# A change to a kernel

A Trainium2 kernel in raw Bass. Each change is traced through the code before it is run; then its result is given, and at the end why.

## The inputs

From the reference program:

~~~python
D_MODEL = 1024
BATCH = 1
SEQ = 512
DEPTH = 1
CHUNK = 64
EPS = 1e-6
A_HEADS = 8
A_KV_HEADS = 2
A_HEAD_DIM = 64
A_GROUP = A_HEADS // A_KV_HEADS
A_WINDOW = 128
A_WINDOW_CHUNKS = A_WINDOW // CHUNK
REL_BUCKETS = 32
REL_MAX_DIST = 128
B_HEADS = 4
B_KEY_DIM = 128
B_VAL_DIM = 128
B_CONV = 4
B_CONV_CH = 2 * B_HEADS * B_KEY_DIM + B_HEADS * B_VAL_DIM
MEM_LEN = 256
X_HEADS = 4
X_HEAD_DIM = 128
N_GROUPS = 4
EXPERTS_PER_GROUP = 8
N_EXPERTS = N_GROUPS * EXPERTS_PER_GROUP
TOP_K_IN_GROUP = 2
D_EXPERT = 256
IN_SIZES = (A_HEADS * A_HEAD_DIM, A_KV_HEADS * A_HEAD_DIM, A_KV_HEADS * A_HEAD_DIM,
            B_HEADS * B_KEY_DIM, B_HEADS * B_KEY_DIM, B_HEADS * B_VAL_DIM, B_HEADS * B_VAL_DIM,
            B_HEADS, B_HEADS, D_MODEL, D_MODEL)
IN_COLS = sum(IN_SIZES)
kernel_name = "hybrid_swa_gdn_hmoe_block"
~~~

The reference program's inputs, by name, type and shape:

~~~text
x: float32 [1, 512, 1024]
mem: float32 [1, 256, 1024]
rel_bias_table: float32 [32, 8]
norm_mix_g: float32 [1, 1024]
w_in: float32 [1, 1024, 4872]
a_sink: float32 [1, 8]
b_conv_w: float32 [1, 4, 1536]
b_A_log: float32 [1, 4]
b_dt_bias: float32 [1, 4]
b_norm_g: float32 [1, 128]
w_up_a: float32 [1, 512, 1024]
w_up_b: float32 [1, 512, 1024]
w_out: float32 [1, 1024, 1024]
norm_x_g: float32 [1, 1024]
norm_mem_g: float32 [1, 1024]
w_cq: float32 [1, 1024, 512]
w_ck: float32 [1, 1024, 512]
w_cv: float32 [1, 1024, 512]
w_co: float32 [1, 512, 1024]
norm_ffn_g: float32 [1, 1024]
w_group_router: float32 [1, 1024, 4]
b_group_router: float32 [1, 4]
w_expert_router: float32 [1, 1024, 32]
b_expert_router: float32 [1, 32]
w_exp_gate: float32 [1, 32, 1024, 256]
w_exp_up: float32 [1, 32, 1024, 256]
w_exp_down: float32 [1, 32, 256, 1024]
norm_final_g: float32 [1024]
~~~

## The kernel

This version passes the check below. Parts that the changes do not touch are left out, as marked.

~~~python
import itertools
from contextlib import ExitStack
import numpy as np
import concourse.bass as bass
from concourse import mybir
F32 = mybir.dt.float32
F32R = mybir.dt.float32r
I32 = mybir.dt.int32
ALU = mybir.AluOpType
ACT = mybir.ActivationFunctionType
AX = mybir.AxisListType.X
P = 128
T = 512
NT = T // P
# ... lines 15 to 17 left out
A_HEADS, A_DIM, WIN = 8, 64, 64
A_KEYS = 3 * WIN
BIAS_W = 192
B_HEADS = 4
X_HEADS = 4
MEM = 256
NM = MEM // P
# ... lines 25 to 38 left out
CHUNK_W = 2048
# ... lines 40 to 47 left out
C_AQ, C_AK, C_BQ, C_BZ, C_AB, C_GA, C_GB = 0, 512, 768, 2304, 2816, 2824, 3848
K_ID, K_INCL, K_STRICT, K_ONES, K_M1T, K_LEVEL = 0, 1, 2, 3, 4, 5
# ... lines 50 to 58 left out
def constants():
# ... lines 60 to 62 left out
    c[:, K_INCL * P:(K_INCL + 1) * P] = i[:, None] <= i[None, :]
    c[:, K_STRICT * P:(K_STRICT + 1) * P] = i[:, None] < i[None, :]
    c[:, K_ONES * P:(K_ONES + 1) * P] = 1.0
    for n, b in enumerate(LEVELS):
# ... lines 67 to 86 left out
    return c, dest.astype(np.int32), np.full((P, SLOTS // P), PAD_DEST, np.int32)
def pieces_after(job):
    k = job[0]
    if k in ("tA", "tk", "tAT", "tv"):
# ... lines 91 to 96 stand in the diff
    jobs += [("z", 0, 0), ("z", 0, 1), ("conv", 0)]
    for i in range(1, 12):
        if i == 4:
            jobs.append(("bias",))
        jobs.append(("conv", i))
        if i in (6, 10):
            jobs.append(("ss", i // 10))
        if i in (7, 11):
            jobs.append(("st", i // 11))
    jobs += [("ab_k",), ("z", 1, 0), ("ab",), ("z", 1, 1), ("gcum",)]
    jobs += [("ak",), ("av",)] + [("aq", j) for j in range(4)]
    def chunk_pair(a, b):
        out = []
        for kind in ("G", "kk", "qk", "tA", "tk", "tAT", "tv"):
# ... lines 111 to 116 left out
        for c in (a, b):
            out += [("u", c)] + [("o1", c)] * (c > 0) + [("S", c)] * (c < NT - 1) + [("o2", c)]
# ... lines 119 to 121 left out
    for job in delta:
        jobs.append(job)
        for _ in range(pieces_after(job)):
            jobs += pieces[:1]
            pieces = pieces[1:]
    jobs += pieces
# ... lines 128 to 136 stand in the diff
    jobs += [(k, 0, t) for k in ("wp", "wo") for t in range(NT)]
# ... lines 138 to 149 stand in the diff
PARTIAL = ("gp", "wp", "g0", "ra", "xw")
LATE_BANKS = {"g0": 0, "ls": 3, "most": 4, "kr": 6}
# ... lines 152 to 157 stand in the diff
    return job[0] in ("conv", "z", "ak", "aq", "gp", "ga", "gb", "ua", "ub", "wp", "wo", "cq", "co")
def low_in_place(c):
    return c[0] in ("ua", "ub") or c == ("wo", 0) or (c[0] == "w_in" and (c[1] < C_BQ or c[1] >= C_GA))
# ... lines 161 to 166 stand in the diff
    if k == "conv":
        return [("w_in", C_BQ + 256 * (job[1] // 2))]
    if k == "z":
        return [("w_in", C_BZ + 256 * job[1])]
    if k == "aq":
        return [("w_in", C_AQ + 128 * (job[1] // 2))]
    if k in ("ak", "av"):
        return [("w_in", C_AK)]
    if k in ("gp", "ga"):
        return [("w_in", C_GA + 256 * (job[1] // 2))]
    if k == "gb":
        return [("w_in", C_GB + 256 * (job[1] // 2))]
    if k in ("ua", "ub"):
        return [(k, 512 * (job[1] // 4))]
    if k in ("wp", "wo"):
        return [("wo", 2 * job[1] + (k == "wo"))]
    if k == "ck":
        return [("ck", 256 * job[1])]
    if k == "cv":
        return [("cv", 256 * job[1])]
    if k == "cq":
        return [("cq", 256 * (job[1] // 2))]
    if k == "co":
        return [("co", 512 * job[2])]
    return []
def program(nc, x, mem, rel_bias_table, norm_mix_g, w_in, a_sink, b_conv_w, b_A_log, b_dt_bias, b_norm_g,
# ... lines 193 to 195 left out
    jobs = job_order()
    at = {job: n for n, job in enumerate(jobs)}
    nth = {}
    for who in ("act", "dve"):
        for n, job in enumerate(j for j in jobs if emptied_by(j) == who):
            nth[job] = n + 1
    xmax_count, xsum_count, sums_after, count = {}, {}, {}, 0
    for hp in range(2):
        for t in range(NT):
            job = ("xs", t, hp)
            xmax_count[job] = count = count + 1
            late = NT - 2 if hp else NT - 1
            sums_after[job] = [("xs", t - 1, hp)] * (0 < t <= late) + [job] * (t >= late)
            for summed in sums_after[job]:
                xsum_count[summed] = count = count + 1
    chunks, last_use = [], {}
    for job in jobs:
# ... lines 213 to 216 left out
    place = {c: n for n, c in enumerate(chunks)}
    first_use = {}
    for job in jobs:
        for c in chunks_of(job):
            first_use.setdefault(c, job)
# ... lines 222 to 233 stand in the diff
    for n, job in enumerate(jobs):
        gates, routes = at["G", 0] <= n <= at["ga", 7], n >= at["ra", LAST_TILE]
        if job[0] in ("gp", "ga"):
            bank_index[job] = BANKS - 1
        elif job[0] == "wo":
            bank_index[job] = bank_index["wp", job[1], job[2]]
        elif job[0] == "xv":
            bank_index[job] = bank_index["xw", job[1]]
        elif job == ("rt", LAST_TILE):
            bank_index[job] = bank_index["ra", LAST_TILE]
        elif job[0] in LATE_BANKS:
# ... lines 245 to 248 left out
        if job[0] in ("wp", "xw", "ra"):
            unfinished.add(bank_index[job])
        elif job[0] in ("wo", "xv") or job == ("rt", LAST_TILE):
            unfinished.discard(bank_index[job])
        before_in_bank[job] = held.get(bank_index[job])
# ... lines 254 to 258 left out
    with ExitStack() as ctx:
# ... lines 260 to 267 left out
        hT = sb("hT", [P, KD, T])
        rows = sb("rows", [P, 2, D])
        with nc.sbuf_tensor("ring_low", [P, RING, CHUNK_W], F32R) as ring_low:
            pass
        ring = sb("ring", [P, RING, CHUNK_W])
        cst = sb("cst", [P, K_SLOT])
# ... lines 274 to 276 left out
        rt = sb("rt", [P, 1280])
        arena_words = 32768
        with nc.sbuf_tensor("arena", [P, arena_words], F32) as arena:
# ... lines 280 to 282 left out
        w_high, w_low = sb("w_high", [P, 2, CHUNK_W], F32R), sb("w_low", [P, 2, CHUNK_W], F32R)
# ... lines 284 to 297 left out
        zs = cut(NT * T, "p (i h d) -> p i h d", i=NT, h=B_HEADS)
# ... lines 299 to 309 left out
        work = {}
# ... lines 311 to 330 left out
        cv = arena[:, 15360:16384].rearrange("p (m c) -> p m c", m=NM)
# ... lines 332 to 337 left out
        probT = [rows[:, n, :].rearrange("p (h m t) -> p h m t", h=X_HEADS, m=NM) for n in range(2)]
# ... lines 339 to 376 left out
        before = cut(160, "p (t e) -> p t e", t=NT + 1)
# ... lines 378 to 396 left out
        def const(k):
            return cst[:, k * P:(k + 1) * P]
        ident = const(K_ID)
        def over_heads(m):
            return m.rearrange("p (o l) -> p o l", o=1).to_broadcast([P, B_HEADS, P])
# ... lines 402 to 405 left out
        small_in, late_in = sem("small_in"), sem("late_in")
        lead_in, lead_hi, diag_ready = sem("lead_in"), sem("lead_hi"), sem("diag_ready")
# ... lines 408 to 410 left out
        w_hi, w_lo = sem("w_hi"), sem("w_lo")
# ... lines 412 to 414 left out
        done = sem("done")
# ... lines 416 to 428 left out
        zth_ready, z_ready, zs_ready = sem("zth_ready"), sem("z_ready"), sem("zs_ready")
# ... lines 430 to 433 left out
        diff_ready, dec_exp, dec_ready = sem("diff_ready"), sem("dec_exp"), sem("dec_ready")
# ... lines 435 to 465 left out
        step = {k: sem("step_" + k) for k in ("act", "dve", "pool")}
        def steps(eng, own):
            counted = {}
            def count(s):
# ... lines 470 to 474 left out
            def after(ins, s=own):
                ins.then_inc(s, 1)
                eng.wait_ge(s, count(s))
# ... lines 478 to 481 left out
        def job_done(eng, job):
            eng.wait_ge(done, at[job] + 1)
# ... lines 484 to 487 left out
        def chunk_free(eng, c):
            if c in part_of and not low_in_place(c):
                eng.wait_ge(w_lo, part_of[c] + 1)
# ... lines 491 to 549 left out
        FIRST, SMALL, LATE = 16 * len(first), 16 * len(small), 16 * len(late)
# ... lines 551 to 589 left out
        def _(sp):
# ... lines 591 to 597 left out
            for n, c in enumerate(chunks):
# ... lines 599 to 612 left out
                if n == RING - 1:
                    for dst, src in small:
                        sp.dma_start(dst, src).then_inc(small_in, 16)
# ... lines 616 to 618 left out
                if n == place[("w_in", C_GB + 768)]:
                    job_done(sp, ("o2", NT - 1))
                    sp.dma_start(mem_rows, mem[0].rearrange("(t p) d -> p t d", p=P)).then_inc(mem_in, 16)
# ... lines 622 to 681 left out
            for n, (t, s) in enumerate(STORES):
# ... lines 683 to 686 left out
        def _(pool):
            after, _, _, _ = steps(pool, step["pool"])
            after(pool.memset(w_ab[:, :, 8:32], 0.0), cleared)
            after(pool.memset(neg_half, -0.5))
            def low_part(m):
                c = split_chunks[m]
                if not low_in_place(c):
                    parts_free(pool, m)
                pool.wait_ge(chunk_in[place[c] % RING], landed(c))
                pool.wait_ge(w_hi, m + 1)
                for kk in range(0, KD, 2):
                    low, full, high = [by_row(tile)[:, kk:kk + 2, split_columns(c)] for tile in (low_of_chunk(c), chunk(c), high_of_chunk(c).bitcast(F32))]
                    after(pool.tensor_tensor(low, full, high, ALU.subtract), w_lo if kk == KD - 2 else step["pool"])
            def low_of_hT(phase, t):
                pool.wait_ge(h_hi_ready[phase], 2 * t + 2)
                s = (slice(0, P), slice(4, KD), slice(t * P, (t + 1) * P))
                after(pool.tensor_tensor(h_lo[s], hT[s], h_hi[s].bitcast(F32), ALU.subtract), pool_lo_ready[phase])
            def totals(c):
                pool.wait_ge(oh_ready, 2 * c + 2)
                after(pool.tensor_tensor(before[:, c + 1, :], before[:, c, :], oh[2][:, c, :], ALU.add), before_ready)
# ... lines 707 to 724 stand in the diff
                    pool.wait_ge(small_in, SMALL)
                    after(pool.tensor_scalar(gain_b, gain_b, 0.5, None, ALU.mult))
                if job[:2] == ("hT", "x") and c == 1 and job[2] < X_POOL:
                    low_of_hT("x", job[2])
                if job in SOFTMAX_AT:
                    t = SOFTMAX_AT[job]
# ... lines 731 to 739 stand in the diff
                if job == ("aq", 0):
                    job_done(pool, ("ak",))
                    after(pool.memset(pt_prev[0:HALF, :, :], 0.0), cleared)
                if k == "G":
                    b = c % 2
                    pool.wait_ge(dec_exp, c + 1)
# ... lines 746 to 752 stand in the diff
                    after(pool.tensor_tensor(work["x"][:, b], work["a"][:, b], over_heads(const(K_LEVEL)), ALU.mult))
                    job_empty(pool, job)
                    after(pool.tensor_tensor(work["xt"][:, b], work["at"][:, b], over_heads(const(K_M1T)), ALU.mult), x0_ready)
                if k == "xs":
# ... lines 757 to 760 left out
                if k == "co" and c == 1:
# ... lines 762 to 776 left out
                if k == "rt" and c == 0:
                    after(pool.memset(before[:, 0, :], 0.0))
                if k == "rt" and c != LAST_TILE - 1:
                    totals(c)
                if k == "rt" and c < NT - 1:
                    pool.wait_ge(hrow_ready, c + 1)
                    pool.dma_start(h_rows[c * P:(c + 1) * P, :], x_row[c]).then_inc(hrow_out[c % 2], 16)
                if job == ("co", LAST_TILE, 1):
# ... lines 785 to 789 left out
            job_done(pool, ("g0", NT - 2))
# ... lines 791 to 794 left out
            def gather(i, b):
                if not isinstance(i, int) or i * UNROLL + b >= DEEP:
                    pool.wait_ge(turned, i * UNROLL + (b + 1 - DEEP))
                pool.tensor_copy(idx[b][0:CAP, :], column(idx_all, slice(0, CAP), i, b)).then_inc(idx_set, 1)
# ... lines 799 to 808 left out
            def put(i, b):
                e1 = i * UNROLL + (b + 1)
                pool.tensor_copy(y_idx[b], column(y_all, slice(0, P), i, b)).then_inc(put_set, 1)
# ... lines 812 to 833 left out
            with pool.If(most > CAP):
# ... lines 835 to 839 left out
                for r, e, n in rounds(pool):
# ... lines 841 to 851 left out
                    pool.tensor_tensor(idx[0][0:CAP, :], y_idx[1][0:CAP, :], idx[1][0:CAP, :], ALU.subtract).then_inc(more_idx, 1)
# ... lines 853 to 861 left out
            for n in range(2):
                own, two = slice(14 + 2 * n, 16 + 2 * n), slice(2 * n, 2 * n + 2)
                v, y, y2 = var[:, two], rstd[:, own], newton[:, two]
                pool.wait_ge(squared, 17 + 2 * n)
                after(pool.tensor_scalar(v, squares[:, own], 1.0 / D, EPS, ALU.mult, ALU.add))
# ... lines 867 to 872 left out
        def _(pe):
            def chunk_here(c):
                pe.wait_ge(chunk_in[place[c] % RING], landed(c))
            def sums(o, pairs):
                for n, (l, r) in enumerate(pairs):
                    ins = pe.matmul(o, l, r, start=(n == 0), stop=(n == len(pairs) - 1))
                return ins
            def split_sums(o, pairs, count=None, place=0):
                count = count or len(pairs)
                for n, ((l_hi, l_lo), (r_hi, r_lo)) in enumerate(pairs, place):
                    pe.matmul(o, l_hi, r_hi, start=(n == 0), stop=False)
                    pe.matmul(o, l_hi, r_lo, start=False, stop=False)
                    ins = pe.matmul(o, l_lo, r_hi, start=False, stop=(n == count - 1))
                return ins
            def w_parts(c, kk, lo, n, k=KD):
                start = kk * (CHUNK_W // k) + lo
# ... lines 889 to 891 left out
            def h_parts(kk, columns=slice(0, T)):
# ... lines 893 to 895 left out
            def emit(job):
                k, o = job[0], bank_of(job)
                oh4 = o.rearrange("p (h l) -> p h l", h=4)
                for c in chunks_of(job) if job != ("z", 0, 0) else []:
                    if split(job):
                        pe.wait_ge(w_hi, part_of[c] + 1)
                        pe.wait_ge(w_lo, part_of[c] + 1)
                    else:
                        chunk_here(c)
                c0 = chunks_of(job)[0] if chunks_of(job) else None
                if k == "vec":
                    pe.wait_ge(first_in, FIRST)
                    n = 4 * KD + 48
                    return pe.transpose(o[:, 0:n], vec_rows[0:n, :], ident[0:n, 0:n])
                if k == "bias":
                    return sums(o[0:A_HEADS, 0:BIAS_W], [(table[0:BUCKETS, :], cst[0:BUCKETS, K_BUCKET:K_BUCKET + BIAS_W])])
                if k == "hT":
                    _, phase, t, q = job
                    if phase in ("ffn", "x"):
                        job_empty(pe, ("co", t, q) if phase == "ffn" else ("wo", q, t))
                        for j in range(4):
                            ins = pe.transpose(oh4[:, j], xres[:, t, (4 * q + j) * P:(4 * q + j + 1) * P], ident)
                        return ins
                    elif phase == "mix":
                        pe.wait_ge(diag_ready, t + 1)
                        for j in range(4):
                            ins = sums(oh4[:, j], [(xres[:, t, (4 * q + j) * P:(4 * q + j + 1) * P], diag[:, t])])
                        return ins
                    pe.wait_ge(rows_ready, t + 1)
                    for j in range(4):
                        ins = pe.transpose(oh4[:, j], mem_rows[:, t, (4 * q + j) * P:(4 * q + j + 1) * P], ident)
                    return ins
                if k in ("conv", "ak", "aq", "gb"):
                    off = 0 if k == "ak" else P * (job[1] % 2)
                    return split_sums(o, [(w_parts(c0, kk, off, P), h_parts(kk)) for kk in range(KD)])
                if k in ("gp", "ga"):
                    kk = job[2] if k == "gp" else KD - 1
                    return split_sums(o, [(w_parts(c0, kk, P * (job[1] % 2), P), h_parts(kk))], KD, kk)
                if k == "ss":
                    half = job[1]
                    if half == 0:
                        pe.wait_ge(small_in, SMALL)
                    pe.wait_ge(sq_ready, 4 * half + 4)
                    for q in range(4):
                        ins = pe.matmul(o[32 * q:32 * q + 32, :], const(K_ONES)[:, 0:32], conv_sq[(4 * half + q) % 6], start=True, stop=True)
                    return ins
                if k == "st":
                    job_empty(pe, ("ss", job[1]))
                    for t in range(NT):
                        ins = sums(o[:, 4 * t:4 * t + 4], [(ss_rows[job[1]][:, t * P:(t + 1) * P], ident[:, 0:P:32])])
                    return ins
                if k == "ab_k":
                    pe.wait_ge(cleared, 1)
                    for kk in range(KD):
                        q = kk % 4
                        ins = pe.matmul(o[32 * q:32 * q + 32, :], w_ab[:, kk, :], hT[:, kk, :], start=(kk < 4), stop=(kk >= 4))
# ... lines 952 to 957 left out
                if job == ("z", 0, 0):
                    pe.wait_ge(w_hi, 1)
                    for t in range(2):
                        to, tok = o[:, 256 * t:256 * t + 256], slice(t * P, (t + 1) * P)
                        pe.wait_ge(h_hi_ready["mix"], 2 * t + 2)
                        for h_of, w_of in ((h_hi, 0), (h_hi, 1), (h_lo, 0)):
# ... lines 964 to 966 left out
                            elif w_of:
                                pe.wait_ge(w_lo, 1)
# ... lines 969 to 972 left out
                if k == "z":
# ... lines 974 to 977 left out
                    for i in range(2):
                        t = 2 * job[2] + i
                        ins = split_sums(o[:, 256 * i:256 * i + 256], [(h_parts(kk, slice(t * P, (t + 1) * P)), w_parts(c0, kk, 0, 256)) for kk in range(KD)])
                    return ins
                if k == "gcum":
                    pe.wait_ge(g_ready, 1)
                    sums(o[:, 0:16], [(const(K_INCL), g_tok)])
# ... lines 985 to 1005 left out
                if k == "pt":
                    _, t, g = job
                    pe.wait_ge(prob_ready, t + 1)
                    s, own = scores_of(t), WIN if t else 0
# ... lines 1010 to 1028 left out
                if k in ("G", "kk", "qk", "tA", "tk", "tAT", "tv", "w", "u", "o1", "o2", "S", "ty", "P", "PX"):
# ... lines 1030 to 1038 left out
                    for s, v in waits.get(k, []):
# ... lines 1040 to 1061 left out
                    for h in range(B_HEADS):
# ... lines 1063 to 1074 left out
                        turn = {"tA": lambda: w["x"][:, h], "tAT": lambda: w["a"][:, h], "tk": lambda: qkv[:, 4 + h, tok],
# ... lines 1076 to 1081 left out
                if k in ("ua", "ub"):
                    f = job[1]
                    if f == 0:
                        for sems in (h_hi_ready, h_lo_ready):
                            pe.wait_ge(sems["y"], 1 if k == "ub" else 2)
# ... lines 1087 to 1185 left out
            for n, job in enumerate(jobs):
# ... lines 1187 to 1190 left out
                emit(job if job[0] != "sc" else ("sc", job[1], job[2] - 2)).then_inc(done, 1)
# ... lines 1192 to 1194 left out
            def turn(b, s):
# ... lines 1196 to 1287 left out
        def _(act):
# ... lines 1289 to 1304 left out
            def norm_rows(phase, tiles, source):
# ... lines 1306 to 1311 left out
                if phase == "mix":
                    lead = chunk(split_chunks[0])
# ... lines 1314 to 1328 left out
            for n, job in enumerate(jobs):
                k, o = job[0], bank_of(job)
                oh4 = o.rearrange("p (h l) -> p h l", h=4)
# ... lines 1332 to 1334 left out
                mine = emptied_by(job) == "act"
# ... lines 1336 to 1368 left out
                if k == "ab":
                    act.wait_ge(small_in, SMALL)
# ... lines 1371 to 1402 left out
                if k == "pt":
# ... lines 1404 to 1406 left out
                    else:
                        copy(pt_prev[HALF:P, 4 * (g - 2):4 * (g - 2) + 4, :], oh4[HALF:P], e)
                if k == "pv":
                    copy(yaT[:, :, c * P:(c + 1) * P], oh4, e)
                if k == "G":
                    act.wait_ge(diff_ready, c + 1)
                    after(nc.scalar.activation(work["e"][:, c % 2], work["e"][:, c % 2], ACT.Exp), dec_exp)
                if k == "tAT":
                    copy(work["at"][:, c % 2], oh4, e)
                if k == "w":
                    copy(work["w"][:, c % 2], oh4, e, scale=-1.0)
                if k == "u":
                    copy(u_sb[:, :, :], oh4, e)
                if k == "ty":
                    copy(ybT[:, :, c * P:(c + 1) * P], oh4, e)
                if job in (("gb", 6), ("cv", 0)):
                    n, y, need = (0, yaT, ("pv", NT - 1)) if k == "cv" else (1, ybT, ("ty", NT - 1))
                    job_empty(act, need)
                    if n == 0:
                        job_done(act, ("hT", "mem", NM - 1, 1))
# ... lines 1427 to 1430 left out
                if job == ("gb", 5):
                    act.wait_ge(mem_in, 16)
                    norm_rows("mem", NM, lambda t: mem_rows[:, t])
                if k == "wo" and job[1] == 1:
                    if c < 2:
                        x_square(c)
                if job[:2] == ("hT", "x") and c == 1:
# ... lines 1438 to 1440 left out
                if k == "cq":
                    copy(cqT[:, c, :], o, e, scale=float(P) ** -0.5)
                if k == "xs":
# ... lines 1444 to 1447 left out
                        act.wait_ge(pool_lo_ready["x"], X_POOL)
                    for i in range(2):
                        h, so = 2 * hp + i, 16 * t
                        n = NORM_TILES["x"] + t
# ... lines 1452 to 1460 stand in the diff
                    copy(h_hi[:, 0:4, c * P:(c + 1) * P], oh4, h_hi_ready["ox"])
                if k == "co" and job[1] == LAST_TILE:
                    _, t, q = job
                    job_empty(act, job)
                    job_done(act, ("xv", t))
                    s = slice(512 * q, 512 * q + 512)
                    after(nc.scalar.activation(normed_row[t][:, s], xres[:, t, s], ACT.Square, accum_out=squares[:, 10 + t:11 + t] if q else squares[:, LAST_HALF]), squared)
                elif k == "co" and c == 1:
# ... lines 1469 to 1471 left out
                if job[:2] == ("hT", "ffn"):
                    _, _, t, q = job
                    copy(x_turned[t][:, 4 * q:4 * q + 4, :], oh4, e)
# ... lines 1475 to 1478 left out
                if k == "rt" and c < NT - 1:
                    act.wait_ge(ffn_rstd, c + 1)
                    job_done(act, job)
# ... lines 1482 to 1488 left out
            def act_experts(i, count):
                for b in range(count):
# ... lines 1491 to 1519 left out
            for n, t in enumerate(LAST_ORDER):
# ... lines 1521 to 1525 left out
        def _(dve):
            after, mark, tell, counted = steps(dve, step["dve"])
            tt, ts, stt = nc.vector.tensor_tensor, nc.vector.tensor_scalar, nc.vector.scalar_tensor_tensor
            e = emptied["dve"]
            def rsqrt(o, v, n, s=None):
# ... lines 1531 to 1533 left out
                for i in range(3):
                    after(tt(tmp, o, o, ALU.mult))
                    after(stt(out=tmp, in0=tmp, scalar=-0.5, in1=v, op0=ALU.mult, op1=ALU.mult))
                    after(stt(out=o, in0=tmp, scalar=1.5, in1=o, op0=ALU.add, op1=ALU.mult), (s if i == 2 else None) or step["dve"])
            def rms(base, n, s=None):
                dve.wait_ge(squared, base + n)
# ... lines 1540 to 1550 stand in the diff
            def turned_by_gains(x, gains=gain_slots):
                return tt(xgT[:, x, :, :], bank[:, 0, :].rearrange("p (k s) -> p k s", k=KD), gains, ALU.mult)
            def tap(i, s):
                n = 3 * KD + 12 * (3 - s) + i
# ... lines 1555 to 1558 left out
            def low_of_hT(phase, t):
                dve.wait_ge(h_hi_ready[phase], 2 * t + 1)
                s = (slice(0, P), slice(0, 4), slice(t * P, (t + 1) * P))
                after(tt(h_lo[s], hT[s], h_hi[s].bitcast(F32), ALU.subtract), h_lo_ready[phase])
                if phase == "x" and t >= X_POOL:
                    dve.wait_ge(h_hi_ready[phase], 2 * t + 2)
                    s = (slice(0, P), slice(4, KD), slice(t * P, (t + 1) * P))
                    after(tt(h_lo[s], hT[s], h_hi[s].bitcast(F32), ALU.subtract), h_lo_ready[phase])
# ... lines 1567 to 1574 left out
            for job in jobs:
                k, o, c = job[0], bank_of(job), job[-1]
                oh4 = o.rearrange("p (h l) -> p h l", h=4)
                mine = emptied_by(job) == "dve"
# ... lines 1579 to 1583 left out
                if job == ("gb", 1):
                    job_empty(dve, ("o2", NT - 1))
                    dve.wait_ge(zs_ready, 4)
                    after(tt(o_stat, o_stat, s_q, ALU.mult))
                    after(tt(o_stat, o_stat, s_q, ALU.mult))
# ... lines 1589 to 1595 stand in the diff
                if mine and k != "rt":
                    job_done(dve, job)
                if k == "vec":
                    after(nc.vector.tensor_copy(cols, o[:, 0:4 * KD + 48]), e)
# ... lines 1600 to 1603 left out
                if k == "hT" and mine:
                    _, phase, t, q = job
                    dst = (memT if phase == "mem" else hT)[:, 4 * q:4 * q + 4, t * P:(t + 1) * P]
                    after(tt(dst, oh4, gcol[phase][:, 4 * q:4 * q + 4].rearrange("p (h o) -> p h o", o=1).to_broadcast([P, 4, P]), ALU.mult), e)
                    if phase != "mem":
                        if t and q == 1:
                            low_of_hT(phase, t - 1)
                        if t == NT - 1 and q == 1:
                            low_of_hT(phase, t)
                            if phase == "x":
                                rms(NORM_TILES["x"], NT)
                if k == "conv":
# ... lines 1616 to 1634 left out
                if k == "ab":
                    dve.wait_ge(small_in, SMALL)
# ... lines 1637 to 1650 left out
                if k == "z":
                    dve.wait_ge(zth_ready, 2 * job[1] + c + 1)
                    z = zs_of(job)
                    after(stt(out=z, in0=z, scalar=1.0, in1=o.rearrange("p (t c) -> p t c", t=2), op0=ALU.add, op1=ALU.mult), z_ready)
                    tell(e)
                if k == "gcum":
                    after(nc.vector.tensor_copy(g_cum, o[:, 0:16]))
                    after(nc.vector.tensor_copy(g_last, o[:, 16:32]))
                    after(tt(e_kd, g_last, g_cum, ALU.subtract), cum_ready)
# ... lines 1660 to 1671 left out
                if k == "sc":
# ... lines 1673 to 1680 left out
                    if g == 3:
# ... lines 1682 to 1686 left out
                        after(tt(stat[:, 0:8], sink, stat[:, 0:8], ALU.subtract), sub_ready)
                if k == "G":
                    b = c % 2
                    dve.wait_ge(coef_ready, 1)
                    for h in range(B_HEADS):
                        ins = ts(work["e"][:, b, h], oh4[:, h], g_cum[:, 4 * c + h:4 * c + h + 1], 0.0, ALU.subtract, ALU.min)
                        mark(ins) if h < 3 else after(ins, diff_ready)
# ... lines 1694 to 1700 stand in the diff
                    tell(e)
                if k == "tA":
                    for h in range(B_HEADS):
                        ins = stt(out=work["a"][:, c % 2, h], in0=oh4[:, h], scalar=s_bk[:, 4 * c + h:4 * c + h + 1], in1=ident, op0=ALU.mult, op1=ALU.subtract)
                        mark(ins) if h < 3 else after(ins, a_ready)
                    tell(e)
                if k == "tk":
                    if c == 0:
                        dve.wait_ge(zero_out, 16)
                    after(tt(work["bgk"][:, c % 2], oh4, per_head(s_bgk, c), ALU.mult))
                    after(tt(work["kd"][:, c % 2], oh4, per_head(s_kd, c), ALU.mult), kside_ready)
                    tell(e)
                if k == "tv":
                    after(tt(work["bv"][:, c % 2], oh4, per_head(s_bv, c), ALU.mult), v_ready)
                    tell(e)
                if k in ("P", "PX"):
                    b, width = job[1] % 2, LEVELS[job[2]]
                    x, xt = work["x"][:, b], work["xt"][:, b]
                    if k == "P" and width == HALF:
                        after(nc.vector.tensor_copy(work["p"][HALF:P, b, :, 0:HALF], half_bank(o, job[2])[HALF:P, :, 0]), e)
                    elif k == "P":
                        after(tt(work["p"][:, b], oh4, over_heads(const(K_LEVEL + job[2])), ALU.mult), e)
                    elif width == HALF:
                        w = columns(xt, job[2], True)[0:HALF]
                        after(tt(w, w, half_bank(o, job[2])[0:HALF], ALU.subtract), e)
                    else:
                        w = columns(xt, job[2], True)
                        after(tt(w, w, half_bank(o, job[2]), ALU.subtract))
                        if width < TURN:
                            after(nc.vector.transpose(x.rearrange("p h l -> p (h l)"), xt.rearrange("p h l -> p (h l)")), e)
                        else:
                            for lo in (0, HALF):
                                even, odd = slice(lo, lo + TURN), slice(lo + TURN, lo + HALF)
                                after(nc.vector.transpose(x[odd, :, even], xt[even, :, odd]), e if lo else step["dve"])
                if k == "o1":
                    after(tt(o_sb[c], oh4, per_head(gam, c), ALU.mult), o1_ready)
                    tell(e)
                if k == "o2":
                    job_done(dve, job)
                    if c == 0:
                        after(nc.vector.tensor_copy(o_sb[0], oh4), o_raw)
                    else:
                        after(tt(o_sb[c], o_sb[c], oh4, ALU.add), o_raw)
                if k == "S":
                    if c == 0:
                        after(nc.vector.tensor_copy(state[:, :, :], oh4), state_ready)
                    else:
                        after(tt(state[:, :, :], state[:, :, :], per_head(e_last, c), ALU.mult))
                        after(tt(state[:, :, :], state[:, :, :], oh4, ALU.add), state_ready)
                    tell(e)
                if k in ("ua", "ub"):
# ... lines 1752 to 1754 left out
                    if k == "ua":
                        dve.wait_ge(e, nth[job])
                        dve.wait_ge(e, nth[("ub", c)])
                        after(tt(g, g, gate_b[:, c, :], ALU.add), merged_ready)
                        for kk in [c - 1] * (c > 0) + [c] * (c == KD - 1):
                            dve.wait_ge(h_hi_ready["m"], kk + 1)
                            after(tt(h_lo[:, kk, :], gate_a[:, kk, :], h_hi[:, kk, :].bitcast(F32), ALU.subtract), h_lo_ready["m"])
                if k == "wo":
                    _, n, t = job
                    if n == 0:
                        dve.wait_ge(x_in[t], 32)
                    xs = xres[:, t, 512 * n:512 * n + 512]
                    after(stt(out=xs, in0=o, scalar=0.5, in1=xs, op0=ALU.mult, op1=ALU.add), e)
                if job in (("gb", 6), ("cv", 0)):
# ... lines 1769 to 1774 stand in the diff
                    after(tt(h_lo[s], oh4, h_hi[s].bitcast(F32), ALU.subtract), e)
                if k == "cv":
                    after(nc.vector.tensor_copy(cv[:, :, 256 * c:256 * c + 256], o.rearrange("p (m c) -> p m c", m=NM)), e)
                if k == "ck":
                    after(nc.vector.tensor_copy(ckT[:, 2 * job[1] + c, :], o[:, 0:MEM]), e)
                if job == ("cv", 0):
                    dve.wait_ge(late_in, LATE)
                    after(tt(w_rt[:, :, :], w_rt[:, :, :], gcol["ffn"].rearrange("p (k o) -> p k o", o=1).to_broadcast([P, KD, 36]), ALU.mult), w_rt_ready)
                if k == "gb" and c == 5:
                    rms(NORM_TILES["mem"], NM, rstd_ready)
                if k == "xs":
                    _, t, hp = job
                    job_done(dve, job)
# ... lines 1788 to 1794 left out
                if k == "co":
                    _, t, n = job
                    xs = xres[:, t, 512 * n:512 * n + 512]
                    after(tt(xs, xs, o, ALU.add), e)
                    if (t, n) == (LAST_TILE, 1):
                        choose_experts(t - 1)
                if k == "rt":
# ... lines 1802 to 1804 left out
                    job_done(dve, job)
# ... lines 1806 to 1812 left out
                    after(ts(pen, cst[:, K_GIOTA:K_GIOTA + GROUPS], sel_g, 1.0, ALU.is_equal, ALU.subtract))
# ... lines 1814 to 1860 left out
            def dve_experts(i, count):
                for b in range(count):
# ... lines 1863 to 1869 left out
                    nc.vector.scalar_tensor_tensor(out=gated, in0=gate_th, scalar=1.0, in1=bank[:, 1, 0:P], op0=ALU.add, op1=ALU.mult).then_inc(step["dve"], 1)
                    dve.wait_ge(step["dve"], e1 + counted[step["dve"].name])
# ... lines 1872 to 1932 left out
~~~

## The check

Each version is built for the chip and then run in the instruction-level simulator with its race detector on. The run must end, and the outputs must be finite and agree with the reference within bounds. A version can fail by a data race, a semaphore race, a deadlock, NaN or inf, wrong values, a read of memory that it has not written, or a refusal by the build. The simulator fills memory that was never written with NaN and refuses most reads of bytes that still belong to an earlier tile.

## Change 1, to the kernel above

~~~diff
--- before.py
+++ after.py
@@ -91,6 +91,8 @@
         return 1
     if k in ("P", "PX") and job[1] % 2:
         return 1 if job[2] < 5 else 2
+    if job == ("qk", 3):
+        return 1
     return 2 if k in ("u", "S") or job == ("w", 1) else 0
 def job_order():
     jobs = [("vec",)] + [("hT", "mix", t, q) for t in range(NT) for q in range(2)]
@@ -128,9 +130,8 @@
     sc = [[("sc", t, 0), ("sc", t, 2), ("sc", t, 1), ("sc", t, 3)] for t in range(NT)]
     pt = [[("pt", t, g) for g in range(4 if t else 2)] for t in range(NT)]
     jobs += sc[0] + [("gb", 0)] + sc[1] + [("gb", 1), ("gb", 2)] + pt[0] + sc[2] + [("gb", 3), ("pv", 0)]
-    jobs += pt[1] + sc[3] + [("gb", 4)] + [("ty", c) for c in range(NT)] + [("pv", 1)] + pt[2] + [("gb", 5), ("pv", 2), ("gb", 6)]
-    jobs += pt[3] + [("gb", 7), ("pv", 3)]
-    jobs += [("hT", "mem", t, q) for t in range(NM) for q in range(2)]
+    jobs += pt[1] + sc[3] + [("gb", 4)] + [("ty", c) for c in range(NT)] + [("pv", 1)] + pt[2] + [("gb", 5), ("pv", 2), ("gb", 6), ("gb", 7)]
+    jobs += pt[3] + [("hT", "mem", t, q) for t in range(NM) for q in range(2)] + [("pv", 3)]
     jobs += [("cv", 0), ("cv", 1)]
     for half in range(2):
         jobs += [(k, f) for k in ("ub", "ua") for f in range(4 * half, 4 * half + 4)]
@@ -138,12 +139,12 @@
     turn = [[("hT", "x", t, q) for t in range(NT)] for q in range(2)]
     jobs += [("wp", 1, 0), ("wp", 1, 1), turn[0][0], ("wp", 1, 2), turn[0][1], ("wp", 1, 3), turn[0][2]]
     jobs += [("wo", 1, 0), turn[0][3], ("wo", 1, 1), turn[1][0], ("wo", 1, 2), turn[1][1], ("wo", 1, 3), turn[1][2]]
-    jobs += [("ck", 0, 0), turn[1][3], ("ck", 0, 1), ("ck", 1, 0), ("cq", 0), ("cq", 1)] + [("xs", t, 0) for t in range(NT)]
-    jobs += [("ck", 1, 1), ("xp", 0, 0), ("xp", 1, 0), ("cq", 2), ("xw", 0), ("xw", 1), ("xp", 2, 0), ("xp", 3, 0), ("cq", 3)]
-    jobs += [("xs", 0, 1), ("xs", 1, 1), ("xs", 2, 1), ("xw", 2), ("xw", 3), ("xp", 0, 1), ("xp", 1, 1), ("xv", 0), ("xs", 3, 1)]
-    jobs += [("xp", 2, 1), ("xv", 1), ("co", 0, 0), ("xp", 3, 1), ("xv", 2), ("co", 1, 0), ("xv", 3), ("co", 0, 1)]
+    jobs += [("ck", 0, 0), turn[1][3], ("ck", 0, 1), ("ck", 1, 0), ("cq", 0), ("cq", 1), ("ck", 1, 1)] + [("xs", t, 0) for t in range(NT)]
+    jobs += [("cq", 2), ("xp", 0, 0), ("xp", 1, 0), ("cq", 3), ("xw", 0), ("xw", 1)]
+    jobs += [("xs", 0, 1), ("xp", 2, 0), ("xs", 1, 1), ("xp", 3, 0), ("xs", 2, 1), ("xw", 2), ("xw", 3), ("xp", 0, 1), ("xp", 1, 1), ("xv", 0)]
+    jobs += [("xs", 3, 1), ("xp", 2, 1), ("xv", 1), ("co", 0, 0), ("xv", 2), ("co", 1, 0), ("co", 0, 1), ("xp", 3, 1)]
     turn = [[("hT", "ffn", t, q) for q in range(2)] for t in range(NT)]
-    jobs += [turn[0][0], ("co", 1, 1), turn[0][1], turn[1][0], ("co", 2, 0), turn[1][1], ("rt", 0), ("co", 2, 1), ("rt", 1), ("pos", 0)]
+    jobs += [turn[0][0], ("xv", 3), ("co", 1, 1), turn[0][1], turn[1][0], ("co", 2, 0), turn[1][1], ("rt", 0), ("co", 2, 1), ("rt", 1), ("pos", 0)]
     jobs += turn[2] + [("co", 3, 0), ("pos", 1), ("rt", 2), ("hT", "ffn", 3, 0), ("co", 3, 1), ("ra", 3), ("kr", 0), ("hT", "ffn", 3, 1), ("pos", 2), ("kr", 1), ("rt", 3)]
     jobs += [("g0", 0), ("g0", 1), ("pos", 3), ("g0", 2), ("g0", 3), ("ls",), ("most",)]
     return jobs
@@ -152,6 +153,7 @@
 EXP_AT = {("sc", 0, 3): 0, ("sc", 1, 3): 1, ("sc", 3, 0): 2, ("pt", 2, 3): 3}
 SOFTMAX_AT = {("gb", 1): 0, ("sc", 2, 0): 1, ("sc", 3, 0): 2, ("gb", 5): 3}
 ON_ACT = {"o2", "tAT", "w", "u", "ty", "ga", "gb", "pt", "pv", "aq", "ak", "av", "cq", "xs", "xp"}
+COPIED_BY_DVE = (("xp", 2, 0), ("xp", 3, 0))
 LAST_TILE = NT - 1
 X_POOL = 2
 def split(job):
@@ -161,6 +163,8 @@
 def emptied_by(job):
     if job[0] in PARTIAL or job[0] == "kr":
         return None
+    if job in COPIED_BY_DVE:
+        return "dve"
     return "act" if job[0] in ON_ACT or job[:2] == ("hT", "ffn") else "dve"
 def chunks_of(job):
     k = job[0]
@@ -222,12 +226,15 @@
     split_chunks = [c for c in chunks if split(first_use[c])]
     part_of = {c: m for m, c in enumerate(split_chunks)}
     split_at = {}
-    said = {("w_in", C_GB + 256): ("o2", NT - 1), ("ub", 0): ("cv", 0), ("cq", 0): ("wo", 1, 3), ("co", 512): ("xp", 3, 1)}
+    said = {("w_in", C_GB + 256): ("o2", NT - 1), ("ub", 0): ("cv", 0), ("cq", 0): ("wo", 1, 3), ("co", 512): ("xs", 3, 1)}
+    for n in range(2, 7):
+        said["w_in", C_BQ + 256 * n if n < 6 else C_BZ + 256] = ("conv", 2 * n - 3)
     for n, job in enumerate((("P", 0, 1), ("PX", 0, 5), ("P", 2, 1), ("PX", 2, 5))):
         said["w_in", C_GA + 256 * (n + 1)] = job
     for m, c in enumerate(split_chunks[1:], 1):
         split_at[said.get(c) or first_use[split_chunks[m - 1]]] = m
-    high_at = {("xs", 3, 1) if job == ("xp", 3, 1) else job: m for job, m in split_at.items()}
+    high_at = split_at
+    low_at = {("gb", 3) if job == ("gb", 2) else job: m for job, m in split_at.items()}
     def before_part(m):
         return split_chunks[m - 2] if m >= 2 else None
     bank_index, before_in_bank, held, unfinished = {}, {}, {}, set()
@@ -707,18 +714,18 @@
                 for j in range(2):
                     after(pool.tensor_scalar(dest_of[j][:, c, :], oh[j][:, c, :], dest_id[:, j * NT + c:j * NT + c + 1], None, ALU.mult), dest_ready if j else step["pool"])
             lead = chunk(split_chunks[0])
-            for half, ready in enumerate((lead_hi, w_hi)):
-                s = slice(half * CHUNK_W // 2, (half + 1) * CHUNK_W // 2)
-                pool.wait_ge(ready, 1)
-                after(pool.tensor_tensor(w_low[:, 0, s], lead[:, s], w_high[:, 0, s].bitcast(F32), ALU.subtract), w_lo if half else step["pool"])
+            for n in range(4):
+                s = slice(n * CHUNK_W // 4, (n + 1) * CHUNK_W // 4)
+                pool.wait_ge((lead_hi, w_hi)[n // 2], 1)
+                after(pool.tensor_tensor(w_low[:, 0, s], lead[:, s], w_high[:, 0, s].bitcast(F32), ALU.subtract), w_lo if n == 3 else step["pool"])
             for t in range(NT):
                 low_of_hT("mix", t)
             job_done(pool, ("hT", "mix", NT - 1, 1))
             for job in jobs:
                 k, c = job[0], job[-1]
-                if job in split_at:
-                    low_part(split_at[job])
-                if job == ("z", 0, 0):
+                if job in low_at:
+                    low_part(low_at[job])
+                if job == ("conv", 1):
                     pool.wait_ge(squared, NT)
                     after(pool.memset(bias[:, :, :], -BIG), cleared)
                     after(pool.memset(xres[:, NT - 1, :], 0.0), cleared)
@@ -731,9 +738,10 @@
                     pool.wait_ge(sum_ready, t + 1)
                     s = scores_of(t)
                     after(pool.tensor_tensor(s, s, per_a_head(t, 2, s.shape[2]), ALU.mult), prob_ready)
-                if k == "z":
-                    pool.wait_ge(z_ready, 2 * job[1] + c + 1)
-                    z = zs[:, 2 * c:2 * c + 2, 2 * job[1]:2 * job[1] + 2, :]
+                for c in {("conv", 1): (0, 1), ("z", 1, 0): (0,), ("z", 1, 1): (1,)}.get(job, ()):
+                    half = int(k == "z")
+                    pool.wait_ge(z_ready, 2 * half + c + 1)
+                    z = zs[:, 2 * c:2 * c + 2, 2 * half:2 * half + 2, :]
                     gains = gain_b.rearrange("p (o l) -> p o l", o=1).to_broadcast([P, 2, P])
                     for t in range(2):
                         after(pool.tensor_tensor(z[:, t], z[:, t], gains, ALU.mult), zs_ready if t else step["pool"])
@@ -746,7 +754,8 @@
                     if c >= 2:
                         job_done(pool, ("tAT", c - 2))
                     after(pool.tensor_tensor(work["a"][:, b], work["e"][:, b], over_heads(const(K_STRICT)), ALU.mult), dec_ready)
-                    after(pool.tensor_tensor(work["e"][:, b], work["e"][:, b], over_heads(const(K_INCL)), ALU.mult), dec_ready)
+                    for own in range(2) if b else ():
+                        after(pool.tensor_tensor(work["e"][:, own], work["e"][:, own], over_heads(const(K_INCL)), ALU.mult), dec_ready)
                 if k == "tAT":
                     b = c % 2
                     pool.wait_ge(a_ready, c + 1)
@@ -1452,9 +1461,9 @@
                         ins = nc.scalar.activation(prob[t][:, h, :], o[:, MEM * i:MEM * i + MEM], ACT.Exp, bias=xstat[:, so + 4 + h:so + 5 + h],
                                                    scale=rstd[:, n:n + 1], accum_out=xstat[:, so + 8 + h:so + 9 + h])
                         after(ins, e if i else step["act"])
-                if k == "xp":
+                if k == "xp" and mine:
                     if job[1] >= 2:
-                        job_done(act, ("xv" if c else "xw", job[1] - 2))
+                        job_done(act, ("xv", job[1] - 2))
                     copy(probT[job[1] % 2][:, 2 * c:2 * c + 2, :, :].rearrange("p h m t -> p (h m) t"), oh4, e)
                 if k == "xv":
                     job_done(act, job)
@@ -1540,11 +1549,11 @@
                 after(ts(var[:, 0:n], squares[:, base:base + n], 1.0 / D, EPS, ALU.mult, ALU.add))
                 rsqrt(rstd[:, base:base + n], var[:, 0:n], n, s)
             after(nc.vector.memset(one, 1.0))
-            for t in range(0, NT, 2):
-                rms(t, 2)
+            for t, count in ((0, 1), (1, 1), (2, 2)):
+                rms(t, count)
                 if t == 0:
                     dve.wait_ge(first_in, FIRST)
-                for tile in (t, t + 1):
+                for tile in range(t, t + count):
                     after(ts(diag[:, tile], ident, rstd[:, tile:tile + 1], None, ALU.mult), diag_ready)
             gain_slots = gain_e.rearrange("p (k o) -> p k o", o=1).to_broadcast([P, KD, CAP])
             first_gain_slots = gcol["ffn"].rearrange("p (k o) -> p k o", o=1).to_broadcast([P, KD, CAP])
@@ -1589,7 +1598,8 @@
                     after(ts(o_stat, o_stat, 1.0 / P, EPS, ALU.mult, ALU.add))
                     rsqrt(o_scale, o_stat, 16)
                     after(tt(o_scale, o_scale, s_q, ALU.mult))
-                    for ch, h in itertools.product(range(NT), range(B_HEADS)):
+                if job in (("gb", 1), ("gb", 3)):
+                    for ch, h in itertools.product((0, 1) if job[1] == 1 else (2, 3), range(B_HEADS)):
                         n = 4 * ch + h
                         ins = stt(out=zs[:, ch, h], in0=o_sb[ch][:, h], scalar=o_scale[:, n:n + 1], in1=zs[:, ch, h], op0=ALU.mult, op1=ALU.mult)
                         mark(ins) if h < 3 else after(ins, y_ready)
@@ -1694,7 +1704,7 @@
                     tell(e)
                 if k in ("kk", "qk"):
                     b, dst, dec = c % 2, *(("x", "a") if k == "kk" else ("aqk", "e"))
-                    dve.wait_ge(dec_ready, 2 * c + (1 if k == "kk" else 2))
+                    dve.wait_ge(dec_ready, 4 * (c // 2) + b + (1 if k == "kk" else 3))
                     for h in range(B_HEADS):
                         ins = stt(out=work[dst][:, b, h], in0=oh4[:, h], scalar=rk16[:, 4 * c + h:4 * c + h + 1], in1=work[dec][:, b, h], op0=ALU.mult, op1=ALU.mult)
                         mark(ins) if h < 3 else after(ins, ap_ready if k == "kk" else aqk_ready)
@@ -1769,6 +1779,9 @@
                     n, y = (0, yaT) if k == "cv" else (1, ybT)
                     dve.wait_ge(h_hi_ready["y"], 2 - n)
                     after(tt(y_lo[:, 4 * n:4 * n + 4, :], y, y_hi[:, 4 * n:4 * n + 4, :].bitcast(F32), ALU.subtract), h_lo_ready["y"])
+                if job in COPIED_BY_DVE:
+                    job_done(dve, ("xw", job[1] - 2))
+                    after(nc.vector.tensor_copy(probT[job[1] % 2][:, 0:2, :, :].rearrange("p h m t -> p (h m) t"), oh4), e)
                 if k == "xv":
                     dve.wait_ge(h_hi_ready["ox"], c + 1)
                     s = (slice(0, P), slice(0, 4), slice(c * P, (c + 1) * P))
~~~

### Trace

1. The hunks in order.
 - `pieces_after`: one gate piece after `("qk", 3)`.
 - `job_order`: `gb 7` moves before `pt[3]`, the `mem` transposes before `pv 3`; `ck 1 1`, `cq 2`, `cq 3`, `xp`, `xv`, `co` reordered.
 - `COPIED_BY_DVE`, `emptied_by`: `xp 2 0` and `xp 3 0` go from `emptied["act"]` to `emptied["dve"]`.
 - `said`, `high_at`, `low_at`: times of weight splitting (`w_high`, `w_low`, `w_hi`, `w_lo`).
 - Pool: lead low part in quarters; `cleared` memsets and first `zs` gains at `("conv", 1)`; `work["e"]` masks at odd `G`.
 - ScalarE: `xp` only if `mine`, waits `xv`.
 - VectorE: `rms` for mix as 1, 1, 2; `zs` scaling split over `gb 1` and `gb 3`; new `dec_ready` values; `probT` copy.

2. `dec_ready`. Even `G` gives one increment (`work["a"]`); odd `G` gives one plus two from `for own in range(2) if b else ()`. The sequence is a0=1, a1=2, e0=3, e1=4, a2=5, a3=6, e2=7, e3=8. The wait `4 * (c // 2) + b + (1 if k == "kk" else 3)` gives kk 1, 2, 5, 6 and qk 3, 4, 7, 8. All match.
 Can `qk 0` wait on a `G 1` that comes later? `chunk_pair` loops over kind with `"G"` first, so both `G` of a pair should precede either `qk`; the inner line is left out. The mask on `e[0]` follows `pool.wait_ge(dec_exp, 2)`, which covers exp 0. VectorE rewrites `e[0]` at `G 2`, after its own `qk 0` waited for 3, which is later than both Pool reads of it. Closed.

3. `zs` gains. VectorE increments `z_ready` in the order z00, z01, z10, z11. At `conv 1`, `half` = 0 and the waits are 1, 2; at `z 1 0` 3; at `z 1 1` 4. Does the loop spoil `c`? After it `c` is 1, 0, 1, equal to `job[-1]` each time. `gain_b` is halved in the block above it, also under `conv 1`, after `small_in`. `zs_ready` still reaches 4, which `gb 1` waits for.

4. `cleared`. The order remains w_ab, bias, xres, pt_prev, so counts keep their meaning. `bias` is a job after `conv 3`, later than `conv 1`. Could an SP wait on the xres memset hold back a chunk Pool now needs first? Pool at `conv 1` runs `low_part(3)` before the memset, needing chunk 3. The SP lines are left out; no printed line shows a wait that early.

5. Split times. Split chunks: 0 = BZ (z 0), 1 = BQ (conv 0, 1), 2 = BQ+256 (conv 2, 3), 3 = BQ+512, 4, 5, 6, 7 = BZ+256. Parts 1, 2 are split at z00 and conv 0. `said` puts n=2 to 6, that is parts 3 to 7, at conv 1, 3, 5, 7, 9.
 Part 3 reuses the slot of part 1, last read by `conv 1`; ScalarE and Pool standing at `conv 1` thus wait for the matmuls of that same job. Is that a cycle? PE's `conv 1` needs part 1, split at z00, and a bank freed by earlier jobs. Middle: part 5 at `conv 5` needs `conv 5`, which needs part 3 from `conv 1`. Last: part 7 at `conv 9` needs part 5, from `conv 5`. `ss 0`, before `conv 7`, needs four squares of early conv jobs. No cycle. Keys do not collide: part 8 takes `first_use` of part 7, `("z", 1, 0)`.

6. `low_at` moves `gb 2` to `gb 3`: this is chunk C_GB+512, first used by `gb 4`. `gb 3` precedes `gb 4`, and no other odd `gb` is a key. For `("co", 512)` both halves run at `xs 3 1`; its slot was last read for `("cq", 256)`, finished by `cq 3`, which is earlier. `co 0 1`, its first reader, is later.

7. The extra piece. The gates accumulate in bank `BANKS - 1`, reserved from `G 0` to `ga 7`; the end of the reservation follows the last piece, through `at["ga", 7]`. Parts for C_GA+768 are set at `P 2 1`. If there are eight pieces per gate and the levels run 1 to 6, about 34 + 1 + 8 = 43 pieces stand before it, gate 5 in progress; gate 6 starts at piece 48. So neither the slot wait nor the first use inverts. The list construction is left out.

8. Lead quarters and mix norms. Quarters 0, 1 wait `lead_hi`, 2, 3 wait `w_hi`; only n=3 raises `w_lo`, so PE's `w_lo` of 1 still covers everything. `rms(0,1)`, `rms(1,1)`, `rms(2,2)` wait `squared` at 1, 2, 4; `diag_ready` still rises four times in tile order. `var` is reused serially, every writer going through `after`.

9. `zs` scaling. `gb 1` does chunks 0, 1; `gb 3` does 2, 3; `y_ready` rises once per chunk in order, and the `ty` jobs come after `gb 4`. Is `o_scale` or `o_sb` overwritten between? `gb 2`, `pt 0`, `sc` and softmax work lies there; the printed part of it on VectorE uses `stat`. The allocations are left out.

10. `probT` copies. `xp 2 0` overwrites `probT[0][:, 0:2]`, last read by `xw 0`; `xp 3 0` likewise after `xw 1`. The lines `job_done(dve, ("xw", job[1] - 2))` and the general `job_done(dve, job)` order both, and `e` is raised once, keeping `nth` right. The operand is 4-byte, PSUM to SBUF; the Trainium skill allows VectorE that read. For `xp t 1` on ScalarE, c = 1, so the `xv` wait is the former one: xv 0 precedes xp 2 1 and xv 1 precedes xp 3 1. PE's wait in `xw` for the copy is left out; if made through `job_empty`, it should follow `emptied_by`.

11. Order of the cross-attention. `ck 1 1`, `cq 2`, `cq 3` precede `xs 0 1`. The xs sequence is unchanged, so `xmax_count` and `xsum_count` hold. VectorE at `xp 2 0` needs prob of `xs 2 0`, whose sum is taken at `xs 3 0`: earlier. Each `xv t` follows its `xp t 1`; `xv 0..3` remain in order, so `h_hi_ready["ox"]` at `c + 1` holds. `co 0 0`, `co 1 0`, `co 0 1`, `co 1 1`, `co 2 0` each come after their `xv`. `hT ffn 0 0` follows `co 0 0`, 0 1 follows `co 0 1`, 1 1 follows `co 1 1`.
 New hazard to ask about: `co 0 1` and `hT ffn 0 0` now precede `xv 3`. ScalarE then writes `x_turned[0]` while `probT[1]` is live. Whether these share bytes is in left-out lines; nothing printed shows it.

12. `gb 7` before `pt 3`: its part is made at `gb 4`. The `mem` transposes run before `pv 3`, and VectorE fills `memT` earlier. `rows_ready` comes from `gb 5`, earlier. At `cv 0` ScalarE waits for both `pv 3` emptied and the last `mem` transpose. Overlap of `memT` with operands of `pv 3` is not printed.

13. Forecast. Every printed count, slot and order agrees. The riskiest new access is the VectorE write into `probT[0][:, 0:2]`, closed by `job_done(dve, ("xw", job[1] - 2))`. The remaining risk is storage shared in unprinted lines (`memT`, `x_turned`), which would appear as a race. The version should pass.

Verdict before the run: it passes the check (chance of passing: 74 in 100).

### Result

The version failed with a data race.

~~~text
RaceCondition: Single-core race (core 0)
READ(cst) without proper synchronization with prior op WRITE(cst) that updates small_in to 16, but this READ only waited on small_in >= 0. The prior op is SDMA packets on HWDGE queue of SP (qSPDynamicHW) engines 0,1,2,3,4,5,6,7,8,9,10,11,12,13,14,15 (#11 on engine 0).
Prior Instruction I-63 :  SP DMACopy out=[dt.float32@cst_set+128:[[1772, 128], [1, 1644]]] in=[dt.float32@in_consts_set+128:[[1845, 128], [1, 1644]]] queue=qSPDynamicHW mode=Copy oob_is_err=True cce_op=AluOpType.bypass single_packet=False ant_dge_precooked=True  update:S[small_in]+=16
Current Instruction I-1744 :  PE Matmult wait:S[emptied_dve]>=8 out=[dt.float32@bank_set+3584:[[4096, 8], [1, 192]]] in=[dt.float32@cst_set+1572:[[1772, 32], [1, 192]], dt.float32@tiny_set+480:[[984, 32], [1, 8]]] start_tensor_calc=True stop_tensor_calc=True tile_size=(32, 32) tile_position=(0, 0)  update:S[done]++1
~~~

## Trying a fix

The message says that PE's matmul of job `bias`, whose only listed wait is `emptied_dve` >= 8, reads `cst` while ordered only after `small_in` >= 0; I-63 raises it to 16. PE has no wait of its own there. In the old order Pool waited for `small_in` at `z 0 0`, before `low_part(2)` at `conv 0`. PE's `conv 2` needed the `w_lo` of 3 that part raises, so `bias` was covered. Change 1 moves Pool's block to `("conv", 1)`, behind `low_part(2)` and even `low_part(3)`. Before `bias`, PE needs no `w_lo` above 3; its own `small_in` wait comes later, at `ss 0`. The read needs an order after the whole load. A wait in `bias` gives it directly and keeps the new Pool timing. Other printed readers are covered.

~~~diff
--- before.py
+++ after.py
@@ -918,4 +918,5 @@
                     return pe.transpose(o[:, 0:n], vec_rows[0:n, :], ident[0:n, 0:n])
                 if k == "bias":
+                    pe.wait_ge(small_in, SMALL)
                     return sums(o[0:A_HEADS, 0:BIAS_W], [(table[0:BUCKETS, :], cst[0:BUCKETS, K_BUCKET:K_BUCKET + BIAS_W])])
                 if k == "hT":
~~~

`SMALL` counts every transfer of `small`, so the wait orders the read of `cst`, and likely of `table`, after its load. No count changes. SP issues these loads at `n == RING - 1`, and `ss 0` already needs the same value, so a cycle is unlikely. The main risk is a second fault hidden by this early stop: storage shared by `memT`, `x_turned` or `probT`, or an order in left-out lines. Chance of passing: 80 in 100.

The patched version passed the check.

The run confirms that ordering `bias` after the whole `small` load ends the race and that no second fault shows in the simulator; the patched version was not run on a chip. The patch cures the fault and keeps all of change 1. PE may now be held at `bias` until the load has landed. Pool's wait could instead return to `("z", 0, 0)`, ahead of `low_part(2)`; that version was not run. That `small` also loads `table` rests on left-out lines. The storage shared by `memT`, `x_turned` or `probT`, which the try named as a risk, raised no race in the passing run.

## Why change 1 failed

The rule is the Trainium skill's, on its DMA page: of a completion count only the full value shows that data has landed, so each reader must be ordered after the landing, here by its own wait or through another engine. Before the change Pool's wait stood ahead of an increment of `w_lo` that PE needed earlier than `bias`. That order was borrowed, and moving the wait removed it. A chip could thus read stale `cst`; that is not run.

The trace in hindsight. Steps 3 and 4 hold on the printed lines, but they stop short. Step 3 noted that the gain block comes "after `small_in`" and "also under `conv 1`", but treated that wait as serving `gain_b` only. Step 4 said that "`bias` is a job after `conv 3`, later than `conv 1`". That compares places in the job list and looks only at the Pool memset. It did not ask what PE itself had waited for.

Step 5 already held the numbers: part 2 at `conv 0`, part 3 at `conv 1`. Putting the moved wait beside them, and `bias` between `conv 3` and `conv 4`, the first user of part 3, would have shown the gap. The `bias` branch of the failing version has no wait, and `if half == 0:` in `ss` shows where PE's own wait on `small_in` stands.

Step 13's "Every printed count, slot and order agrees" is therefore false: this order was not checked. Its claim that the remaining risk is storage shared in unprinted lines is false too: the race is on `cst`, and the waits that decide it are printed. Its forecast that the version should pass falls with them.

To carry over. When a change moves a semaphore wait later on one engine, list every other engine's reads and writes of the data behind that semaphore, and check whether any was ordered only through a later increment of the engine that waited, directly or by way of a third engine.
